# A change to a kernel

A Trainium2 kernel in Tile for eight cores. Each change is traced through the code before it is run; then its result is given, and at the end why.

## The inputs

From the reference program:

~~~python
D_MODEL = 1024
BATCH = 1
SEQ = 512
DEPTH = 2
N_EVEN = (DEPTH + 1) // 2
N_ODD = DEPTH // 2
EPS = 1e-6
ROPE_THETA = 10000.0
Q_BLOCK = 128
MLA_HEADS = 8
MLA_Q_LORA = 384
MLA_KV_LORA = 256
MLA_NOPE = 64
MLA_ROPE = 32
MLA_V = 64
DIFF_HEADS = 4
DIFF_HD = 64
DIFF_V = 2 * DIFF_HD
A_IN = MLA_Q_LORA + MLA_KV_LORA + MLA_ROPE + 2 * DIFF_HEADS * 2 * DIFF_HD + DIFF_HEADS * DIFF_V
A_MIX = MLA_HEADS * MLA_V + DIFF_HEADS * DIFF_V
SSM_HEADS = 8
SSM_HEADDIM = 64
SSM_INNER = SSM_HEADS * SSM_HEADDIM
SSM_GROUPS = 2
SSM_STATE = 128
SSM_CONV = 4
SSM_CHUNK = 128
SSM_CONV_DIM = SSM_INNER + 2 * SSM_GROUPS * SSM_STATE
HG_HEADS = 4
HG_EXPAND = 128
HG_VDIM = 128
HG_KDIM_TOTAL = HG_HEADS * HG_EXPAND
HG_WIDTH = HG_HEADS * HG_VDIM
HG_CHUNK = 64
S_IN = SSM_INNER + SSM_CONV_DIM + SSM_HEADS + 2 * HG_KDIM_TOTAL + 2 * HG_WIDTH
S_MIX = SSM_INNER + HG_WIDTH
D_FF = -(-8 * D_MODEL // (3 * 256)) * 256
kernel_name = 'hybrid_mla_diffattn_ssd_hgrn2_block'
~~~

The reference program's inputs, by name, type and shape, before any split over the cores:

~~~text
x: bfloat16 [1, 512, 1024]
norm_mix: bfloat16 [2, 1024]
norm_ffn: bfloat16 [2, 1024]
norm_final: bfloat16 [1024]
a_w_in: bfloat16 [1, 1024, 2208]
a_q_norm: bfloat16 [1, 384]
a_w_uq: bfloat16 [1, 384, 768]
a_kv_norm: bfloat16 [1, 256]
a_w_ukv: bfloat16 [1, 256, 1024]
a_lq1: bfloat16 [1, 64]
a_lk1: bfloat16 [1, 64]
a_lq2: bfloat16 [1, 64]
a_lk2: bfloat16 [1, 64]
a_subln: bfloat16 [1, 128]
a_w_out: bfloat16 [1, 1024, 1024]
s_w_in: bfloat16 [1, 1024, 3592]
s_conv_w: bfloat16 [1, 4, 1024]
s_conv_b: bfloat16 [1, 1024]
s_dt_bias: bfloat16 [1, 8]
s_a_log: bfloat16 [1, 8]
s_d: bfloat16 [1, 8]
s_norm: bfloat16 [1, 512]
h_g_norm: bfloat16 [1, 128]
h_lower_bound: bfloat16 [2, 512]
s_w_out: bfloat16 [1, 1024, 1024]
ffn_gate: bfloat16 [2, 1024, 2816]
ffn_up: bfloat16 [2, 1024, 2816]
ffn_down: bfloat16 [2, 2816, 1024]
~~~

## The kernel

This version passes the check below. Parts that the changes do not touch are left out, as marked.

~~~python
import contextlib
import numpy as np
import ml_dtypes
import concourse.bass as bass
from concourse import mybir
from concourse.kernels.custom_comms import mesh
A = mybir.AluOpType
F = mybir.ActivationFunctionType
AX = mybir.AxisListType
BF = mybir.dt.bfloat16
FP = mybir.dt.float32
G8 = [list(range(8))]
EPS = 1e-6
def input_shard_spec():
    e = ("core_a", "core_b", "hbm")
    return {
        "x": (None, e, None),
        "s_dt_bias": (None, e),
        "s_a_log": (None, e),
        "s_d": (None, e),
        "ffn_gate": (None, None, e),
        "ffn_up": (None, None, e),
    }
LEV = [64, 32, 16, 8, 4, 2, 1]
# ... lines 25 to 53 left out
    def msk(n):
        return (r // (2 * n) == c // (2 * n)) & (r % (2 * n) < n) & (c % (2 * n) >= n)
# ... lines 56 to 60 left out
def kernel(tc, ins, outs):
    nc = tc.nc
    V, S, Pq, T = nc.vector, nc.scalar, nc.gpsimd, nc.tensor
    D = nc.sync
    pid = nc.sync.partition_id()
    out_flat = outs[0][0]
    with tc.sbuf_pool(name="cst", bufs=1) as cp, tc.sbuf_pool(name="wts", bufs=1) as wp, \
            tc.sbuf_pool(name="act", bufs=1) as ap_, tc.sbuf_pool(name="rot", bufs=2) as rp, \
            tc.psum_pool(name="ps", bufs=5) as pp, tc.psum_pool(name="pt", bufs=2) as pt, \
            tc.psum_pool(name="pw", bufs=1) as pw_:
        def mm(shape=(128, 512)):
            return pp.tile(list(shape), FP, name="mm", tag="mm")
        def trp():
            return pt.tile([128, 512], BF, name="trp", tag="trp")
        SHARE = {"fin0": "E", "fin1": "wuq", "wbig": "E", "TT": "wuq", "u": "qr", "lf": "qs", "th": "hnf", "yt": "cn", "dbg": "hhi", "xd": "cT0",
                 "gt0": "dX", "gt1": "dr", "gt2": "dc", "gt3": "dQ", "kg": "vsnd", "qg": "vrv", "AD": "sndd", "snd1": "sndm",
                 "rc1": "rcvd", "grc": "rcvm", "kt": "hhi2", "pk": "wuq", "bt": "hnf", "bs": "qr", "lfh": "hlo", "lfl": "hTl", "ob": "hhi", "s1": "chi", "yn": "clo",
                 "ksnd": "amb", "qsnd": "qr", "krv": "qs", "qrv": "kt2", "conv1": "dV", "zg": "dK", "ot": "hhi2", "olr": "rs", "od": "AT0", "wro": "cacc0",
                 "conv0": "kt2", "cin0": "cacc0", "seg1": "csq", "seg2": "chi2", "seg3": "cT1", "dd": "krs", "dg0": "hrc0", "dg1": "hrc1", "dg2": "hrc2", "qA": "AT1", "qB": "AT2", "qrs": "AT3", "osq": "csq", "on": "chi2"}
        TSHARE = {"sg": "P", "hm": "PT", "seg": "PT"}
        def act_tile(name, shape, dt=FP):
            return ap_.tile(list(shape), dt, name=name, tag=SHARE.get(name, name))
        def tmp(name, shape, dt=FP, bufs=None):
            return rp.tile(list(shape), dt, name=name, tag=TSHARE.get(name, name), bufs=bufs)
        SYNC = mybir.DependencyInfo(mybir.DependencyClass.Sync, mybir.DependencyReason.DATA)
        stream = []
        NOSYNC = mybir.DependencyInfo(mybir.DependencyClass.NoSync, mybir.DependencyReason.DATA)
        sp_last = [None]
        def ordered(out, in_, gate=None):
            d = D.dma_start(out=out, in_=in_)
            if sp_last[0] is not None:
                tc.add_manual_dep(d.ins, sp_last[0].ins.name, NOSYNC, reason="load order")
            if gate is not None:
                tc.add_manual_dep(d.ins, gate.ins.name, SYNC, reason="load gate")
            sp_last[0] = d
            return d
        def wload(out, in_, gate=None, depth=3):
            d = ordered(out, in_, gate)
            if len(stream) >= depth:
                tc.add_manual_dep(d.ins, stream[-depth].ins.name, SYNC, reason="weight stream")
            stream.append(d)
            return d
        last_trig = [None]
        def xchg(items, stream):
            known = {i.name for i in nc.cur_bb.bb.instructions}
            with contextlib.ExitStack() as st:
                if last_trig[0] is not None:
                    st.enter_context(tc.issue_after(last_trig[0]))
                with tc.collective(replica_groups=G8, shared_outs=[it[0] for it in items], sems=len(items), stream=stream) as cc:
                    for (o_, i_, kind, pat), sem in zip(items, cc.sems):
# ... lines 111 to 114 left out
            if last_trig[0] is not None:
                tc.add_manual_dep(first, last_trig[0].name, NOSYNC, reason="exchange order")
            last_trig[0] = trig
        wz = cp.tile([128, 512], BF, name="wz")
        V.memset(wz[:], 0.0)
        last_warm = [None]
        def warm(n, after=None):
            if not n:
                return
            p = pw_.tile([128, 512], FP, name="warm", tag="warm")
            for _ in range(n):
                if after is None:
                    T.matmul(p[:], lhsT=wz[:, 0:128], rhs=wz[:], start=True, stop=True)
                else:
                    with tc.issue_after(after.ins):
                        last_warm[0] = T.matmul(p[:], lhsT=wz[:, 0:128], rhs=wz[:], start=True, stop=True)
        xb = act_tile("xb", [128, 512], BF)
        S.dma_start(out=xb[0:64, :], in_=ins["x"][0, :, 0:512])
# ... lines 133 to 135 left out
        def load_norm(name, src, q):
            t = cp.tile([128, 512], BF, name="wn_" + name)
            for h in range(2):
                q(out=t[h * 64:(h + 1) * 64, :],
                            in_=src[h * 512:(h + 1) * 512].partition_broadcast(64))
            wnorm[name] = t
        wnorm["m0"] = cp.tile([128, 512], BF, name="wn_m0")
        Pq.dma_start(out=wnorm["m0"][0:64, :], in_=ins["norm_mix"][0][0:512].partition_broadcast(64))
        cd = bf_consts()
        offs, o = {}, 0
# ... lines 146 to 148 left out
        W = o
        arr = np.concatenate(list(cd.values()), 1).astype(ml_dtypes.bfloat16)
        cdram = nc.inline_tensor(arr, name="cbf")
        ct = cp.tile([128, W], BF, name="ct")
        early = offs["mgt"][0]
        def C(name):
            a, n = offs[name]
            return ct[:, a:a + n]
# ... lines 157 to 160 left out
        pairsum = cp.tile([128, 128], FP, name="pairsum")
        D.dma_start(out=pairsum[:], in_=nc.inline_tensor(ps_np, name="pairs")[:])
        D.dma_start(out=wnorm["m0"][64:128, :], in_=ins["norm_mix"][0][512:1024].partition_broadcast(64))
        S.dma_start(out=ct[:, 0:128], in_=cdram[:, 0:128])
        identf = cp.tile([128, 128], FP, name="identf")
        V.tensor_copy(out=identf[:], in_=ct[:, 0:128])
        epst = cp.tile([128, 1], FP, name="epst")
        V.memset(epst[:], EPS)
        wcq = wp.tile([128, 8, 672], BF, name="wcq", tag="win")
        awin = ins["a_w_in"][0].rearrange("(k p) f -> p k f", p=128)
        for kk in range(4):
            D.dma_start(out=wcq[:, 2 * kk:2 * kk + 2, :], in_=awin[:, 2 * kk:2 * kk + 2, 0:672])
        wbig = act_tile("wbig", [128, 4096], BF)
        wd3 = wbig[:, 0:2048].rearrange("p (k f) -> p k f", k=8)
        wukv = wbig[:, 2048:4096].rearrange("p (k f) -> p k f", k=2)
        qnb = cp.tile([128, 384], BF, name="qnb")
        krt = cp.tile([128, 64], FP, name="krt")
        qrt = cp.tile([128, 3, 64], FP, name="qrt")
        wuq = act_tile("wuq", [128, 3, 768], BF)
        lqk = cp.tile([128, 4, 64], BF, name="lqk")
        subln = cp.tile([128, 1], BF, name="subln")
        SC = 96 ** -0.5
# ... lines 183 to 189 left out
        D.dma_start(out=krt[64:128, :], in_=cstok)
        def load_mla(gate):
            def D_(**kw):
                ordered(gate=gate, **kw)
            D_(out=wd3[:, :, 0:64], in_=awin[:, :, bass.ds(pid * 64 + 672, 64)])
            D_(out=wd3[:, :, 64:128], in_=awin[:, :, bass.ds(pid * 64 + 1184, 64)])
# ... lines 196 to 198 left out
            ang16 = (invm[:, None] * np.arange(512, dtype=np.float32)[None, :])
            tabs = np.stack([np.cos(ang16), -np.sin(ang16), np.sin(ang16)], 1) * SC
            tabs = tabs.reshape(16, 3, 8, 64).transpose(2, 0, 1, 3)[:, None].repeat(8, 1).reshape(8, 128, 192)
            D_(out=qrt[:].rearrange("p a b -> p (a b)"),
# ... lines 203 to 207 left out
        def load_gu(l):
            w = wp.tile([128, 2, 8, 352], BF, name="wgu", tag="wgu")
            for j, n in enumerate(("ffn_gate", "ffn_up")):
                v = ins[n][l].rearrange("(k p) f -> p k f", p=128)
                for kk in range(4):
                    wload(w[:, j, 2 * kk:2 * kk + 2, :], v[:, 2 * kk:2 * kk + 2, :])
            return w
        def load_down(l):
            wdn = wp.tile([128, 24, 1024], BF, name="wdn", tag="wdn")
            jobs = []
            dv = ins["ffn_down"][l].rearrange("(r f) n -> f r n", f=352)
            for m in range(3):
                sz = 128 if m < 2 else 96
                for hh in range(8):
                    jobs.append((wdn[0:sz, m * 8 + hh, :], dv[m * 128:m * 128 + sz, hh, :]))
            return wdn, jobs
        pg4, ph2 = pid // 4, pid // 2
        cw = cp.tile([128, 4], BF, name="cw")
        cb = cp.tile([128, 1], BF, name="cb")
        bcoff = 512 + pg4 * 128 + (ph2 % 2) * 256 + (pid % 2) * 64
        sc = cp.tile([128, 3], BF, name="sc")
        hl = cp.tile([128, 2, 128], BF, name="hl")
        snw = cp.tile([128, 8], BF, name="snw")
        def load_params0():
            for j in range(2):
                ordered(out=hl[:, j, :], in_=ins["h_lower_bound"][j, bass.ds(ph2 * 128, 128)].partition_broadcast(128), gate=gate1)
            for j, n in enumerate(("s_dt_bias", "s_a_log", "s_d")):
                ordered(out=sc[:, j:j + 1], in_=ins[n][0].partition_broadcast(128))
            load_norm("f0", ins["norm_ffn"][0], ordered)
        def load_params1():
            cwv = ins["s_conv_w"][0].rearrange("k c -> c k")
            cbv = ins["s_conv_b"][0].unsqueeze(1)
            for p0, src in ((0, pid * 64), (64, bcoff)):
                ordered(out=cw[p0:p0 + 64, :], in_=cwv[bass.ds(src, 64), :])
                ordered(out=cb[p0:p0 + 64, :], in_=cbv[bass.ds(src, 64), :])
        def load_params2():
            def q(out, in_):
                with tc.issue_after(last_trig[0]):
                    Pq.dma_start(out=out, in_=in_)
            load_norm("m1", ins["norm_mix"][1], q)
            load_norm("f1", ins["norm_ffn"][1], q)
            load_norm("fin", ins["norm_final"], q)
            q(out=snw[0:64, :], in_=ins["s_norm"][0].rearrange("(r p) -> p r", p=64))
            gnv = ins["h_g_norm"][0].rearrange("(r p) -> p r", p=64)
            q(out=snw[64:128, 0:2], in_=gnv)
        X = act_tile("X", [128, 512])
# ... lines 254 to 257 left out
        def rms_scale(src, name):
            sq = tmp("nsq", [128, 512], BF)
            ss = tmp("nss", [128, 1])
            S.activation(out=sq[:], in_=src[:], func=F.Square, accum_out=ss[:])
            p = mm()
            last_mm[0] = T.matmul(p[:, 0:1], lhsT=pairsum[:], rhs=ss[:], start=True, stop=True)
            v = tmp("nv", [128, 1])
            S.activation(out=v[:], in_=p[:, 0:1], func=F.Ln, scale=1.0 / 1024, bias=epst[:])
            r = tmp("nr", [128, 1])
            last_r[0] = S.activation(out=r[:], in_=v[:], func=F.Exp, scale=-0.5)
            return r
        def transpose512(src):
            p = trp()
            for c in range(4):
                last_tr[0] = T.transpose(p[:, c * 128:(c + 1) * 128], src[:, c * 128:(c + 1) * 128], C("ident"))
            return p
        def gather_hn(src, scale, wn, dst, fill=0):
# ... lines 275 to 277 left out
            for k in range(2):
                cs = slice(k * 256, (k + 1) * 256)
                V.scalar_tensor_tensor(out=dst[:, cs], in0=src[:, cs], scalar=scale[:], in1=wn[:, cs], op0=A.mult, op1=A.mult)
                p = trp()
                for c in range(2):
                    last_tr[0] = T.transpose(p[:, c * 128:(c + 1) * 128], dst[:, k * 256 + c * 128:k * 256 + (c + 1) * 128], C("ident"))
                last_ht[0] = V.tensor_copy(out=hT[:, cs], in_=p[:, 0:256])
                items.append((ev[k][:], hT[:, cs].rearrange("p (b t) -> p b t", t=64), "repeat", "R p b t -> S p b (R t)"))
            warm(fill, last_tr[0])
            xchg(items, "ag")
            return ev, hT
        KO = [0, 4, 1, 5, 2, 6, 3, 7]
        def hk(hn, b):
            x = (b % 4) * 2 + b // 4
            return hn[x // 4][:, x % 4, :]
        def kb(b):
            h, c = b // 4, b % 4
            return c * 128 + h * 64
        warm(8)
        r = rms_scale(xb, "m0")
        warm(6, last_mm[0])
        hhi = act_tile("hhi", [128, 512], BF)
        hn0, hTi = gather_hn(xb, r, wnorm["m0"], hhi)
# ... lines 301 to 307 left out
        for t, src in enumerate((hTi, hTl)):
            if t:
                for cs in (slice(0, 256), slice(256, 512)):
                    V.tensor_tensor(out=hlo[:, cs], in0=hnf[:, cs], in1=hhi[:, cs], op=A.subtract)
                    p = trp()
                    for c in range(2):
                        T.transpose(p[:, c * 128:(c + 1) * 128], hlo[:, cs][:, c * 128:(c + 1) * 128], C("ident"))
                    S.copy(out=hTl[:, cs], in_=p[:, 0:256])
            for x, b in enumerate(KO if t else range(8)):
                st, sp = (x == 0 and t == 0), (x == 7 and t == 1)
                l = src[:, kb(b):kb(b) + 64]
                T.matmul(pc[0:64, 0:384], lhsT=l, rhs=wcq[:, b, 0:384], start=st, stop=sp)
                lastc = T.matmul(pc[64:128, 0:288], lhsT=l, rhs=wcq[:, b, 384:672], start=st, stop=sp)
        warm(9, lastc)
        csq = act_tile("csq", [128, 384], BF)
        css = act_tile("css", [128, 1])
        S.activation(out=csq[0:64, :], in_=pc[0:64, 0:384], func=F.Square, accum_out=css[0:64, :])
        S.activation(out=csq[64:128, 0:256], in_=pc[64:128, 0:256], func=F.Square, accum_out=css[64:128, :])
# ... lines 326 to 329 left out
        V.tensor_tensor(out=krs[64:128, 0:16], in0=pc[64:128, 272:288], in1=krt[64:128, 32:48], op=A.mult)
        V.tensor_tensor(out=krs[64:128, 16:32], in0=pc[64:128, 256:272], in1=krt[64:128, 48:64], op=A.mult)
        V.tensor_tensor(out=cn[64:128, 256:288], in0=pc[64:128, 256:288], in1=krt[64:128, 0:32], op=A.mult)
        V.tensor_tensor(out=cn[64:128, 256:288], in0=cn[64:128, 256:288], in1=krs[64:128, :], op=A.add)
        V.tensor_copy(out=chi[64:128, 256:288], in_=cn[64:128, 256:288])
        cv = act_tile("cv", [128, 1])
        S.activation(out=cv[0:64, :], in_=css[0:64, :], func=F.Ln, scale=1.0 / 384, bias=epst[0:64, :])
        S.activation(out=cv[64:128, :], in_=css[64:128, :], func=F.Ln, scale=1.0 / 256, bias=epst[64:128, :])
        cr = act_tile("cr", [128, 1])
        S.activation(out=cr[:], in_=cv[:], func=F.Exp, scale=-0.5)
        for dst in (chi, cn):
            V.scalar_tensor_tensor(out=dst[:, 0:256], in0=pc[:, 0:256], scalar=cr[:], in1=qnb[:, 0:256], op0=A.mult, op1=A.mult)
            V.scalar_tensor_tensor(out=dst[0:64, 256:384], in0=pc[0:64, 256:384], scalar=cr[0:64, :], in1=qnb[0:64, 256:384], op0=A.mult, op1=A.mult)
        V.tensor_tensor(out=clo[:, 0:288], in0=cn[:, 0:288], in1=chi[:, 0:288], op=A.subtract)
        V.tensor_tensor(out=clo[0:64, 288:384], in0=cn[0:64, 288:384], in1=chi[0:64, 288:384], op=A.subtract)
        cT = [act_tile("cT%d" % t, [128, 5, 64], BF) for t in range(2)]
        ksnd = act_tile("ksnd", [96, 2, 8, 64], BF)
        def lat(t, src):
            pa, pb = trp(), trp()
            after = lastc if t == 0 else lastq
            for j in range(3):
                with tc.issue_after(after.ins):
                    T.transpose(pa[:, j * 64:(j + 1) * 64], src[0:64, j * 128:(j + 1) * 128], C("ident")[0:64, 0:64])
            for j in range(2):
              with tc.issue_after(after.ins):
                T.transpose(pb[:, j * 64:(j + 1) * 64], src[64:128, j * 128:(j + 1) * 128], C("ident")[64:128, 64:128])
            with tc.issue_after(after.ins):
                T.transpose(pb[64:96, 128:192], src[64:128, 256:288], C("ident")[64:128, 64:128])
            e, e2 = (S.copy, V.tensor_copy) if t == 0 else (V.tensor_copy, S.copy)
            e(out=cT[t][:, 0:3, :], in_=pa[:, 0:192].rearrange("p (a b) -> p a b", b=64))
            e2(out=cT[t][:, 3:5, :], in_=pb[:, 0:128].rearrange("p (a b) -> p a b", b=64))
            e2(out=ksnd[64:96, t, :, :], in_=pb[64:96, 128:192].unsqueeze(1).broadcast_to([32, 8, 64]))
        lat(0, chi)
        pq = mm()
        for b in KO:
            lastq = T.matmul(pq[:], lhsT=wd3[:, b, 0:128], rhs=hk(hn0, b), start=(b == 0), stop=(b == 7))
        dX = act_tile("dX", [128, 512], BF)
        lat(1, clo)
        gate0 = S.copy(out=dX[:], in_=pq[:])
        wro = act_tile("wro", [128, 3, 2, 128], BF)
        for x in range(2):
            with tc.issue_after(last_trig[0]):
                Pq.tensor_copy(out=wro[:, :, x, :].rearrange("p k (h a) -> p k h a", a=16),
                               in_=wuq[:].rearrange("p k (h d) -> p k h d", d=96)[:, :, :, 64 + 16 * x:80 + 16 * x])
        pkv, pqn, pqr = mm(), mm(), mm()
        lkv = [None]
        def kv_mm(t):
            for h in range(8):
                for j in range(2):
                    lkv[0] = T.matmul(pkv[:, h * 64:(h + 1) * 64], lhsT=wukv[:, j, h * 128:(h + 1) * 128], rhs=cT[t][:, 3 + j, :],
                             start=(t + h + j == 0), stop=(t + h + j == 9))
        def q_mm(t):
            for h in range(8):
                for j in range(3):
                    T.matmul(pqn[0:64, h * 64:(h + 1) * 64], lhsT=wuq[:, j, h * 96:h * 96 + 64], rhs=cT[t][:, j, :],
                             start=(t + h + j == 0), stop=(t + h + j == 10))
        def r_mm(t):
            for x in range(2):
                for j in range(3):
                    T.matmul(pqr[:, x * 64:(x + 1) * 64], lhsT=wro[:, j, x, :], rhs=cT[t][:, j, :],
                             start=(t + x + j == 0), stop=(t + x + j == 4))
        for t in range(2):
            with tc.issue_after(lastq.ins):
                kv_mm(t)
        lastkv = lkv[0]
        prot = mm()
        with tc.issue_after(lastkv.ins):
            lastrot = T.matmul(prot[:], lhsT=C("pd"), rhs=dX[:], start=True, stop=True)
        dr = act_tile("dr", [128, 512], BF)
        dc = act_tile("dc", [128, 512], BF)
        V.tensor_tensor(out=dc[:], in0=dX[:], in1=C("cosd"), op=A.mult)
        V.tensor_tensor(out=dr[:], in0=prot[:], in1=C("sind"), op=A.mult)
        dQ = act_tile("dQ", [64, 512], BF)
        V.tensor_tensor(out=dQ[:], in0=dc[0:64, :], in1=dr[0:64, :], op=A.add)
        dK = act_tile("dK", [64, 512], BF)
        dkadd = V.tensor_tensor(out=dK[:], in0=dc[64:128, :], in1=dr[64:128, :], op=A.add)
        for f in (q_mm, r_mm):
            for t in range(2):
                with tc.issue_after(lastrot.ins):
                    f(t)
        h8 = lambda t: t.rearrange("p (s t) -> p s t", t=64)
        S.copy(out=ksnd[0:64, 0], in_=h8(pkv[0:64, :]))
        V.tensor_tensor(out=ksnd[0:64, 1], in0=h8(pkv[0:64, :]), in1=ksnd[0:64, 0], op=A.subtract)
        krv = act_tile("krv", [96, 2, 8, 64], BF)
        qA = act_tile("qA", [128, 2, 64])
        qB = act_tile("qB", [128, 2, 64])
        pr2 = pqr[:, 0:128].rearrange("p (x t) -> p x t", t=64)
        V.tensor_tensor(out=qA[:], in0=pr2, in1=qrt[:, 0:1, :].broadcast_to([128, 2, 64]), op=A.mult)
        V.tensor_tensor(out=qB[:, 0, :], in0=pqr[:, 64:128], in1=qrt[:, 1, :], op=A.mult)
        V.tensor_tensor(out=qB[:, 1, :], in0=pqr[:, 0:64], in1=qrt[:, 2, :], op=A.mult)
        V.tensor_tensor(out=qA[:], in0=qA[:], in1=qB[:], op=A.add)
        qrs = act_tile("qrs", [128, 2, 2, 64], BF)
        V.tensor_copy(out=qrs[:, 0], in_=qA[:])
        gate1 = V.tensor_tensor(out=qrs[:, 1], in0=qA[:], in1=qrs[:, 0], op=A.subtract)
        qrv = act_tile("qrv", [96, 2, 8, 64], BF)
        qsnd = act_tile("qsnd", [64, 2, 8, 64], BF)
        S.activation(out=qsnd[:, 0], in_=h8(pqn[0:64, :]), func=F.Copy, scale=SC)
        V.scalar_tensor_tensor(out=qsnd[:, 1], in0=h8(pqn[0:64, :]), scalar=SC, in1=qsnd[:, 0], op0=A.mult, op1=A.subtract)
        vsnd = act_tile("vsnd", [128, 8, 64], BF)
        S.copy(out=vsnd[64:128], in_=h8(pkv[64:128, :]))
        vrv = act_tile("vrv", [128, 8, 64], BF)
        pat4 = "R p x S t -> S p x R t"
        xchg([(krv[:], ksnd[:], "rearrange", pat4)]
             + [(qrv[0:64], qsnd[:], "rearrange", pat4)]
             + [(qrv[64 + 16 * x:80 + 16 * x], qrs[:, :, x, :], "rearrange", "R (S a) v t -> S a v R t") for x in range(2)]
             + [(vrv[64:128], vsnd[64:128], "rearrange", "R p S t -> S p R t")], "mla")
        load_params2()
        dV = act_tile("dV", [128, 4, 128], BF)
        pvs = []
        def pv_mm(tiles):
            if not pvs:
                pvs.append(mm())
            for i in tiles:
                for b in range(8):
                    T.matmul(pvs[0][:, i * 128:(i + 1) * 128], lhsT=hk(hn0, b)[:, i * 128:(i + 1) * 128], rhs=wd3[:, b, 128:256], start=(b == 0), stop=(b == 7))
        v_ops = {
            0: [lambda: pv_mm((0, 1))],
            1: [lambda: pv_mm((2, 3))],
            2: [lambda: S.copy(out=dV[:], in_=pvs[0][:].rearrange("p (a b) -> p a b", b=128))]}
        lp = act_tile("lp", [128, 2, 64])
        ls = act_tile("ls", [128, 2])
        le = act_tile("le", [128, 2])
        lam = act_tile("lam", [128, 1])
        lneg = act_tile("lneg", [128, 1])
        lc = act_tile("lc", [128, 1])
        lic = act_tile("lic", [128, 1])
        lnl = act_tile("lnl", [128, 1])
        leps = act_tile("leps", [128, 1])
        lthr = act_tile("lthr", [128, 1])
        sub8 = act_tile("sub8", [128, 1])
        lambda_ops = {
            5: [lambda: V.tensor_tensor(out=lp[:, 0, :], in0=lqk[:, 0, :], in1=lqk[:, 1, :], op=A.mult),
                lambda: V.tensor_tensor(out=lp[:, 1, :], in0=lqk[:, 2, :], in1=lqk[:, 3, :], op=A.mult)],
            7: [lambda: V.tensor_reduce(out=ls[:], in_=lp[:], op=A.add, axis=AX.X)],
            8: [lambda: S.activation(out=le[:], in_=ls[:], func=F.Exp)],
            9: [lambda: V.scalar_tensor_tensor(out=lam[:], in0=le[:, 0:1], scalar=0.2, in1=le[:, 1:2], op0=A.add, op1=A.subtract),
                 lambda: V.tensor_scalar(out=sub8[:], in0=subln[:], scalar1=0.8, scalar2=None, op0=A.mult),
                 lambda: V.tensor_scalar(out=lneg[:], in0=lam[:], scalar1=-1.0, scalar2=None, op0=A.mult)],
            10: [lambda: V.tensor_scalar(out=lc[:], in0=lam[:], scalar1=lneg[:], scalar2=1.0, op0=A.max, op1=A.max),
                 lambda: V.reciprocal(out=lic[:], in_=lc[:])],
            11: [lambda: V.tensor_tensor(out=lnl[:], in0=lneg[:], in1=lic[:], op=A.mult),
                 lambda: V.tensor_scalar(out=leps[:], in0=lic[:], scalar1=lic[:], scalar2=EPS, op0=A.mult, op1=A.mult),
                 lambda: V.tensor_scalar(out=lthr[:], in0=lic[:], scalar1=3.4028e38, scalar2=lic[:], op0=A.mult, op1=A.mult)]}
        def attn(terms, Vt, dv, scale, out_t):
            st = {}
            def unit(i):
                n = (i + 1) * 128
                v = {}
                def s_mm():
                    if "O" not in st:
                        st["O"] = mm()
                    v["S"] = Sp = mm()
                    for x, (q, k) in enumerate(terms):
                        T.matmul(Sp[:, 0:n], lhsT=q[:, i * 128:n], rhs=k[:, 0:n], start=(x == 0), stop=False)
                    T.matmul(Sp[:, i * 128:n], lhsT=C("ident"), rhs=C("nmq"), start=False, stop=True)
                def s_max():
                    v["m"] = mx = tmp("mx", [128, 1], bufs=4)
                    with tc.issue_after(gate1.ins):
                        V.tensor_reduce(out=mx[:], in_=v["S"][:, 0:n], op=A.max, axis=AX.X, negate=True)
                    if scale != 1.0:
                        v["m"] = ms = tmp("ms", [128, 1], bufs=4)
                        V.tensor_scalar(out=ms[:], in0=mx[:], scalar1=scale, scalar2=None, op0=A.mult)
                def s_exp():
                    v["P"] = tmp("P", [128, 512], BF, bufs=3)
                    v["l"] = tmp("l", [128, 1], bufs=4)
                    S.activation(out=v["P"][:, 0:n], in_=v["S"][:, 0:n], func=F.Exp, bias=v["m"][:], scale=scale, accum_out=v["l"][:])
                def s_norm():
                    rl = tmp("rl", [128, 1], bufs=4)
                    V.reciprocal(out=rl[:], in_=v["l"][:])
                    V.tensor_scalar(out=v["P"][:, 0:n], in0=v["P"][:, 0:n], scalar1=rl[:], scalar2=None, op0=A.mult)
                def s_tr():
                    v["tp"] = trp()
                    for j in range(i + 1):
                        T.transpose(v["tp"][:, j * 128:(j + 1) * 128], v["P"][:, j * 128:(j + 1) * 128], C("ident"))
                def s_ev():
                    v["PT"] = tmp("PT", [128, 512], BF, bufs=3)
                    S.copy(out=v["PT"][:, 0:n], in_=v["tp"][:, 0:n])
                def s_pv():
                    for j in range(i + 1):
                        st["pe"] = T.matmul(st["O"][0:dv, i * 128:n], lhsT=Vt[:, j, :], rhs=v["PT"][:, j * 128:(j + 1) * 128], start=(j == 0), stop=(j == i))
                def s_out():
                    st["last"] = V.tensor_copy(out=out_t[:, i * 128:n], in_=st["O"][0:dv, i * 128:n])
                return [s_mm, s_max, s_exp, s_norm, s_tr, s_ev, s_pv, s_out]
            return st, [unit(i) for i in (3, 2, 1, 0)]
        mV = act_tile("mV", [128, 4, 64], BF)
        def mla_v():
            pv2 = trp()
            vf = vrv[64:128].rearrange("p r t -> p (r t)")
            for i in range(4):
                T.transpose(pv2[:, i * 64:(i + 1) * 64], vf[:, i * 128:(i + 1) * 128], C("ident")[64:128, 64:128])
            V.tensor_copy(out=mV[:], in_=pv2[:, 0:256].rearrange("p (a b) -> p a b", b=64))
        sndd = act_tile("sndd", [128, 512], BF)
        dst_, dun = attn([(dQ[:], dK[:])], dV, 128, 1.0, sndd[:])
        f2 = lambda t, x: t[:, x].rearrange("p r t -> p (r t)")
        qh, ql, kh, kl = f2(qrv, 0), f2(qrv, 1), f2(krv, 0), f2(krv, 1)
        sndm = act_tile("sndm", [64, 512], BF)
        mst, mun = attn([(qh, kh), (qh, kl), (ql, kh)], mV, 64, 1.0, sndm[:])
        rcvd = act_tile("rcvd", [128, 8, 64], BF)
        rcvm = act_tile("rcvm", [64, 8, 64], BF)
        r2 = rcvd[:].rearrange("p (h m) t -> p m h t", m=2)
        ot = act_tile("ot", [128, 4, 64])
        od = act_tile("od", [128, 4, 64])
        osq = act_tile("osq", [128, 256], BF)
        odf = od[:].rearrange("p a b -> p (a b)")
        olr = act_tile("olr", [128, 256])
        pss = []
        def pss_mm():
            pss.append(mm())
            T.matmul(pss[0][:, 0:256], lhsT=C("ones0"), rhs=osq[:], start=True, stop=True)
        combine_ops = {
            10: [lambda: xchg([(rcvd[:], h8(sndd[:]), "rearrange", "R p S t -> S p R t")], "do")],
            12: [lambda: V.tensor_scalar(out=ot[:], in0=r2[:, 1], scalar1=lnl[:], scalar2=None, op0=A.mult),
                 lambda: V.scalar_tensor_tensor(out=od[:], in0=r2[:, 0], scalar=lic[:], in1=ot[:], op0=A.mult, op1=A.add)],
            13: [lambda: V.tensor_tensor(out=osq[:], in0=odf, in1=odf, op=A.mult)],
            14: [pss_mm]}
        seq = dun + mun
        with tc.manual_schedule(engines={mybir.EngineType.PE, mybir.EngineType.Activation, mybir.EngineType.DVE}):
            for tick in range(8 + 7):
                for stage in (4, 0, 6, 3, 1, 7, 2, 5):
                    u = tick - stage
                    if 0 <= u < 8:
                        if u == 4 and stage == 4:
                            mla_v()
                        seq[u][stage]()
                for op in v_ops.get(tick, []) + lambda_ops.get(tick, []) + combine_ops.get(tick, []):
                    op()
                warm(2 if tick >= 8 else 0)
        mlast = mst["last"]
        xchg([(rcvm[:], h8(sndm[:]), "rearrange", "R p S t -> S p R t")], "mo")
        pss = pss[0]
        S.activation(out=olr[:], in_=pss[:, 0:256], func=F.Ln, scale=1.0 / 128, bias=leps[:])
        oexp = S.activation(out=olr[:], in_=olr[:], func=F.Exp, scale=-0.5)
        V.scalar_tensor_tensor(out=olr[:], in0=pss[:, 0:256], scalar=lthr[:], in1=olr[:], op0=A.is_lt, op1=A.mult)
        on = act_tile("on", [128, 256], BF)
        on_op = V.scalar_tensor_tensor(out=on[:], in0=odf, scalar=sub8[:], in1=olr[:], op0=A.mult, op1=A.mult)
        pres = mm()
        T.matmul(pres[:], lhsT=C("ident"), rhs=xb[:], start=True, stop=False)
        awout = wp.tile([128, 12, 1024], BF, name="awout")
        aov = ins["a_w_out"][0, 512:1024, :].rearrange("(r p) f -> p r f", p=128)
        for kk in range(2):
            wload(awout[:, 8 + 2 * kk:10 + 2 * kk, :], aov[:, 2 * kk:2 * kk + 2, :])
        aov = ins["a_w_out"][0, 0:512, :].rearrange("(r p) f -> p r f", p=64)
        for kk in range(2):
            wload(awout[0:64, 4 * kk:4 * kk + 4, :], aov[:, 4 * kk:4 * kk + 4, :], gate=gate1)
        load_params0()
        gu0 = load_gu(0)
        load_params1()
        wdn0, jobs0 = load_down(0)
        for o_, i_ in jobs0[0:6]:
            wload(o_, i_, gate=mlast)
        ld = act_tile("ld", [128, 128])
        lb = act_tile("lb", [128, 128])
        om = act_tile("om", [128, 128])
        omh = act_tile("omh", [128, 128])
        na = act_tile("na", [128, 1])
        cwf = act_tile("cwf", [128, 4])
        cbf = act_tile("cbf", [128, 1])
        scf = act_tile("scf", [128, 3])
        with tc.issue_after(on_op.ins):
            V.tensor_tensor(out=ld[:], in0=hl[:, 0, :], in1=hl[:, 1, :], op=A.subtract)
        S.activation(out=lb[:], in_=ld[:], func=F.Exp)
        naexp = S.activation(out=na[:], in_=sc[:, 1:2], func=F.Exp)
        tc.add_manual_dep(naexp.ins, oexp.ins.name, mybir.DependencyInfo(mybir.DependencyClass.NoSync, mybir.DependencyReason.DATA), reason="order")
        with tc.issue_after(on_op.ins):
            V.tensor_scalar(out=lb[:], in0=lb[:], scalar1=1.0, scalar2=None, op0=A.add)
            V.reciprocal(out=lb[:], in_=lb[:])
            V.tensor_scalar(out=om[:], in0=lb[:], scalar1=-1.0, scalar2=1.0, op0=A.mult, op1=A.add)
            V.tensor_scalar(out=omh[:], in0=om[:], scalar1=0.5, scalar2=None, op0=A.mult)
            V.tensor_scalar(out=na[:], in0=na[:], scalar1=-1.0, scalar2=None, op0=A.mult)
            V.tensor_copy(out=scf[:], in_=sc[:])
        def own_res(res, lhsT, after):
            p = mm()
            with tc.issue_after(after.ins):
                T.matmul(p[:], lhsT=lhsT, rhs=res[:], start=True, stop=False)
            return p
        xsum = [None]
        def own_mm(p, pairs, fill=3):
            n = len(pairs)
            for x, (l, w) in enumerate(pairs):
                T.matmul(p[0:64, :], lhsT=l, rhs=w[:, 0:512], start=False, stop=(x == n - 1))
                lm = T.matmul(p[64:128, :], lhsT=l, rhs=w[:, 512:1024], start=False, stop=(x == n - 1))
            warm(fill, lm)
            xsum[0] = p
            last_own[0] = lm
        last_own = [None]
        own_mm(pres, [(rcvm[:, rr, :], awout[0:64, rr, :]) for rr in range(8)]
                        + [(on[:, h * 64:(h + 1) * 64], awout[:, 8 + h, :]) for h in range(4)])
        def finish(ob):
            fin = [act_tile("fin%d" % k, [128, 8, 256], BF) for k in range(2)]
            xchg([(fin[k][:], ob[:, k * 256:(k + 1) * 256], "repeat", "R p f -> S p R f") for k in range(2)], "fin")
            ov = out_flat.rearrange("(r t) (h k f) -> h k t r f", t=64, h=2, k=2)
            for k in range(2):
                for h, q in ((0, D), (1, S)):
                    q.dma_start(out=ov[h, k], in_=fin[k][h * 64:(h + 1) * 64])
        keep = [None]
        def norm_gather(name, fill):
            p = xsum[0]
            rr = rms_scale(p, name)
            warm(4, last_mm[0])
            with tc.issue_after(last_r[0].ins):
                S.preload_act_table_set("silu_and_others")
            hb = tmp("hb", [128, 512], BF)
            hn = gather_hn(p, rr, wnorm[name], hb, fill)[0]
            keep[0] = V.tensor_copy(out=X[:], in_=p[:])
            return hn
        def pack(w):
            pk = act_tile("pk", [128, 8, 192], BF)
            for c0, n in ((0, 64), (128, 32)):
                for j in range(2):
                    with tc.issue_after(last_trig[0]):
                        s0 = 256 + c0 // 2
                        Pq.tensor_copy(out=pk[:, :, c0 + j * n:c0 + (j + 1) * n], in_=w[:, j, :, s0:s0 + n])
            return pk
        def ffn(hn, w, pk, wdn):
            pres = own_res(X, identf[:], last_warm[0])
            rc = [act_tile("hrc%d" % m, [128, 8, 64], BF) for m in range(3)]
            hms = [tmp("hm", [128, 512], BF, bufs=3) for _ in range(3)]
            def act_mul(m):
                pg, pu = mm(), mm()
                parts = [(pg, 0, KO[0:4]), (pu, 1, KO[0:4]), (pg, 0, KO[4:8]), (pu, 1, KO[4:8])]
                for p, j, bs in (parts if m == 0 else [(pg, 0, KO), (pu, 1, KO)]):
                    for b in bs:
                        T.matmul(p[:], lhsT=w[:, j, b, m * 128:m * 128 + 128], rhs=hk(hn, b), start=(b == 0), stop=(b == 7))
                sg = tmp("sg", [128, 512], BF, bufs=3)
                S.activation(out=sg[:], in_=pg[:], func=F.Silu)
                V.tensor_tensor(out=hms[m][:], in0=pu[:], in1=sg[:], op=A.mult)
# ... lines 656 to 675 left out
            for m in range(3):
                sz = 128 if m < 2 else 96
                ex.append((rc[m][0:sz], h8(hms[m][0:sz, :]), "rearrange", "R p S t -> S p R t"))
            with tc.issue_after(lsil.ins):
                S.preload_act_table_set("natural_log_exp_and_others")
            xchg(ex, "ffn")
            pairs = []
            for m in range(3):
                sz = 128 if m < 2 else 96
                for q in range(8):
                    pairs.append((rc[m][0:sz, q, :], wdn[0:sz, m * 8 + q, :]))
            own_mm(pres, pairs)
        swin = ins["s_w_in"][0].rearrange("(k p) f -> p k f", p=128)
        w1 = wp.tile([128, 8, 580], BF, name="w1", tag="win")
# ... lines 690 to 692 left out
        swout = wp.tile([128, 12, 1024], BF, name="awout", tag="awout")
# ... lines 694 to 697 left out
        for o_, i_ in jobs0[6:]:
            wload(o_, i_, gate=gate2)
        for dst, src, n in cols[0:5]:
            wload(w1[:, :, dst:dst + n], swin[:, :, bass.ds(src, n)])
        ffn(hn, gu0, pk0, wdn0)
        hn = norm_gather("m1", 9)
        gate2 = last_ht[0]
        for dst, src, n in cols[5:8]:
            wload(w1[:, :, dst:dst + n], swin[:, :, bass.ds(src, n)], gate=gate2)
        half = (early + W) // 2
        wload(ct[:, early:half], cdram[:, early:half])
        wload(ct[:, half:W], cdram[:, half:W])
        gu1 = load_gu(1)
        with tc.issue_after(keep[0].ins):
# ... lines 712 to 714 left out
        def proj(c0, n, p0=0):
            p = mm()
            for b in KO:
                T.matmul(p[p0:p0 + n, :], lhsT=w1[:, b, c0:c0 + n], rhs=hk(hn, b), start=(b == 0), stop=(b == 7))
            return p
# ... lines 720 to 723 left out
        with tc.issue_after(last_trig[0]):
            Pq.memset(cin[:, 0:3], 0.0)
        with tc.issue_after(last_trig[0]):
            for k in range(4):
                Pq.tensor_scalar(out=dg[:, k, :], in0=ident, scalar1=cwf[:, k:k + 1], scalar2=None, op0=A.mult)
            Pq.tensor_scalar(out=dd[:], in0=ident[0:64, 0:64], scalar1=scf[0:64, 2:3], scalar2=None, op0=A.mult)
        th = act_tile("th", [128, 4, 128])
        hv = act_tile("hv", [128, 4, 64], BF)
# ... lines 732 to 755 left out
        def load_swout(j):
            for kk in range(2):
                wload(swout[j * 64:(j + 1) * 64, 4 * kk:4 * kk + 4, :], sov[j][:, 4 * kk:4 * kk + 4, :], gate=gate3)
        nx = act_tile("nx", [128, 4])
        V.tensor_scalar(out=nx[:], in0=dtr[:], scalar1=scf[:, 0:1], scalar2=None, op0=A.add)
        nab = act_tile("nab", [128, 4])
        V.tensor_scalar(out=nab[:], in0=nx[:], scalar1=-1.0, scalar2=None, op0=A.mult)
        V.tensor_tensor(out=nab[:], in0=nab[:], in1=nx[:], op=A.min)
# ... lines 764 to 771 left out
        V.tensor_copy(out=cin[:, 3:515], in_=pxb[:])
# ... lines 773 to 797 left out
        for o_, i_ in jobs1[0:16]:
            wload(o_, i_)
        for h in (slice(0, 2), slice(2, 4)):
            V.tensor_copy(out=lfh[:, h], in_=lf[:, h])
            V.tensor_tensor(out=lfl[:, h], in0=lf[:, h], in1=lfh[:, h], op=A.subtract)
        for h in (slice(0, 2), slice(2, 4)):
            V.tensor_scalar(out=kt[:, h], in0=u[:, h], scalar1=-1.0, scalar2=1.0, op0=A.mult, op1=A.add)
        pk_ = trp()
        for i in range(4):
            T.transpose(pk_[:, i * 128:(i + 1) * 128], kt[:, i, :], ident)
        kg = act_tile("kg", [128, 512], BF)
        V.tensor_copy(out=kg[:], in_=pk_[:])
        dts = act_tile("dts", [128, 4])
        V.scalar_tensor_tensor(out=dts[:], in0=nx[:], scalar=0.0, in1=nab[:], op0=A.max, op1=A.add)
        av = act_tile("av", [128, 4])
        V.tensor_scalar(out=av[:], in0=dts[:], scalar1=na[:], scalar2=None, op0=A.mult)
        ahb = act_tile("ahb", [128, 4], BF)
        V.tensor_copy(out=ahb[:], in_=av[:])
        ah = act_tile("ah", [128, 2, 4])
        V.tensor_copy(out=ah[:, 0, :], in_=ahb[:])
        V.tensor_tensor(out=ah[:, 1, :], in0=av[:], in1=ah[:, 0, :], op=A.subtract)
        q4 = qg[:].rearrange("p (i l) -> p i l", i=4)
        k4 = kg[:].rearrange("p (i l) -> p i l", i=4)
        E = act_tile("E", [128, 9, 4, 128], BF)
        TT = act_tile("TT", [128, 9, 4, 128], BF)
        KS = act_tile("KS", [128, 3, 128], BF)
        AT = [act_tile("AT%d" % j, [128, 512 - j * 128], BF) for j in range(3)]
        AD = act_tile("AD", [128, 4, 128], BF)
        r4 = lambda t: t[:].rearrange("p (a b) -> p a b", b=128)
        def sel_mask(name):
            return C(name).bitcast(mybir.dt.uint16).unsqueeze(1).broadcast_to([128, 4, 128])
        lv0 = offs["lv64"][0]
        def level(x):
            p = mm()
            for i in range(4):
                for t, lt in enumerate((lfh, lfl)):
                    T.matmul(p[:, i * 128:(i + 1) * 128], lhsT=lt[:, i, :], rhs=ct[:, lv0 + x * 128:lv0 + (x + 1) * 128], start=(t == 0), stop=(t == 1))
            return S.activation(out=E[:, x], in_=r4(p), func=F.Exp)
        def halves(x, n):
            b3 = lambda t: t.rearrange("p i (b two n) -> p i b two n", two=2, n=n)
            ev, tv, qv, kv = b3(E[:, x]), b3(TT[:, x]), b3(q4), b3(k4)
            V.tensor_tensor(out=tv[:, :, :, 1, :], in0=ev[:, :, :, 1, :], in1=qv[:, :, :, 1, :], op=A.mult)
            V.tensor_tensor(out=tv[:, :, :, 0, :], in0=ev[:, :, :, 0, :], in1=kv[:, :, :, 0, :], op=A.mult)
        lastexp = [None]
        def score(x, n):
            p = mm()
            for i in range(4):
                T.matmul(p[:, i * 128:(i + 1) * 128], lhsT=TT[:, x, i, :], rhs=TT[:, x, i, :], start=True, stop=True)
            V.copy_predicated(out=AD[:], mask=sel_mask("mk%d" % n), data=r4(p))
        def cross(j):
            p = mm()
            for i in range(j + 1, 4):
                T.matmul(p[:, (i - j - 1) * 128:(i - j) * 128], lhsT=crossk[(j, i)], rhs=TT[:, 7, i, :], start=True, stop=True)
            S.copy(out=AT[j][:, 128:512 - j * 128], in_=p[:, 0:384 - j * 128])
        amb = act_tile("amb", [128, 2, 2, 4, 128], BF)
        am, ab_ = amb[:, 0], amb[:, 1]
        segs = [act_tile("seg%d" % j, [128, 512 - j * 128], BF) for j in range(4)]
        def seg_ops(t, eng):
            for i in range(4):
                eng.tensor_scalar(out=am[:, t, i, :], in0=C("mgt"), scalar1=ah[:, t, i:i + 1], scalar2=None, op0=A.mult)
                if i:
                    eng.tensor_scalar(out=ab_[:, t, i, :], in0=C("ones"), scalar1=ah[:, t, i:i + 1], scalar2=None, op0=A.mult)
        def seg(j):
            n = 512 - j * 128
            pd_ = mm()
            first = True
            for m in range(j, 4):
                for t in range(2):
                    l = am[:, t, j, :] if m == j else ab_[:, t, m, :]
                    T.matmul(pd_[:, (m - j) * 128:n], lhsT=l, rhs=C("cm")[:, 0:512 - m * 128], start=first, stop=False)
                    first = False
            T.matmul(pd_[:, 0:128], lhsT=ident, rhs=C("nmk"), start=False, stop=True)
            return S.activation(out=segs[j][:], in_=pd_[:, 0:n], func=F.Exp)
        seg_ops(0, V)
        seg_ops(1, Pq)
        level(3)
        halves(3, 8)
        level(8)
        Pq.tensor_tensor(out=TT[:, 8, 0:3], in0=E[:, 8, 0:3], in1=k4[:, 0:3], op=A.mult)
        p = mm()
        for i in range(4):
            T.matmul(p[:, i * 128:(i + 1) * 128], lhsT=kg[:, i * 128:(i + 1) * 128], rhs=qg[:, i * 128:(i + 1) * 128], start=True, stop=True)
        V.tensor_tensor(out=AD[:], in0=r4(p), in1=ident.unsqueeze(1).broadcast_to([128, 4, 128]), op=A.mult)
        level(4)
        halves(4, 4)
        level(7)
        tot = act_tile("tot", [128, 4])
        Pq.tensor_copy(out=tot[:, 1:3].unsqueeze(2), in_=E[:, 7, 1:3, 127:128])
        Pq.tensor_scalar(out=KS[:, 0, :], in0=TT[:, 8, 0, :], scalar1=tot[:, 1:2], scalar2=None, op0=A.mult)
        Pq.tensor_tensor(out=TT[:, 7, 1:4], in0=E[:, 7, 1:4], in1=q4[:, 1:4], op=A.mult)
        Pq.tensor_scalar(out=KS[:, 1, :], in0=KS[:, 0, :], scalar1=tot[:, 2:3], scalar2=None, op0=A.mult)
        Pq.tensor_scalar(out=KS[:, 2, :], in0=TT[:, 8, 1, :], scalar1=tot[:, 2:3], scalar2=None, op0=A.mult)
        crossk = {(0, 1): TT[:, 8, 0, :], (0, 2): KS[:, 0, :], (0, 3): KS[:, 1, :], (1, 2): TT[:, 8, 1, :], (1, 3): KS[:, 2, :], (2, 3): TT[:, 8, 2, :]}
        score(3, 8)
# ... lines 892 to 909 left out
        def ssd_score(j):
            n = 512 - j * 128
            pcb = mm()
            T.matmul(pcb[:, 0:n], lhsT=Bc[:, j * 128:(j + 1) * 128], rhs=Cc[:, j * 128:512], start=True, stop=True)
            gt = act_tile("gt%d" % j, [128, 512], BF)
            V.tensor_tensor(out=gt[:, 0:n], in0=pcb[:, 0:n], in1=segs[j][:], op=A.mult)
            gts.append(gt)
        px = trp()
        for i in range(4):
            T.transpose(px[:, i * 64:(i + 1) * 64], xs[0:64, i * 128:(i + 1) * 128], ident[0:64, 0:64])
        ssd_score(0)
        V.tensor_tensor(out=xd[:], in0=px[:, 0:256].rearrange("p (a b) -> p a b", b=64), in1=dts[:].unsqueeze(2).broadcast_to([128, 4, 64]), op=A.mult)
        pA = mm()
        for i in range(4):
            T.matmul(pA[:, i * 128:(i + 1) * 128], lhsT=TT[:, 0, i, :], rhs=TT[:, 0, i, :], start=True, stop=True)
            for x, n in ((1, 32), (2, 16)):
                for b in range(64 // n):
                    s0 = b * 2 * n
                    T.matmul(pA[s0:s0 + n, i * 128 + s0 + n:i * 128 + s0 + 2 * n], lhsT=TT[:, x, i, s0:s0 + n], rhs=TT[:, x, i, s0 + n:s0 + 2 * n], start=True, stop=True, tile_position=(0, s0))
        V.copy_predicated(out=AD[:], mask=sel_mask("mbig"), data=r4(pA))
        seg(2)
# ... lines 931 to 938 left out
        YO = mm()
        T.matmul(YO[0:64, :], lhsT=dd[:], rhs=xs[0:64, :], start=True, stop=False)
        HO = mm()
        for j in range(4):
# ... lines 943 to 950 left out
        for j in range(4):
            n = 512 - j * 128
            yl = T.matmul(YO[0:64, j * 128:512], lhsT=xd[:, j, :], rhs=gts[j][:, 0:n], start=False, stop=(j == 3))
        warm(4, yl)
        V.tensor_tensor(out=snd1[0:64, :], in0=YO[0:64, :], in1=zg[0:64, :], op=A.mult)
        xchg([(grc[64:128], h8(zg[64:128, :]), "rearrange", "R p S t -> S p R t"),
              (rc1[64:128], h8(snd1[64:128, :]), "rearrange", "R p S t -> S p R t"),
              (rc1[0:64], h8(snd1[0:64, :]), "rearrange", "R p S t -> S p R t")], "mo")
        pk1 = pack(gu1)
        s1 = act_tile("s1", [128, 8, 64], BF)
# ... lines 961 to 963 left out
        for p0, ng, pat, cnt in ((64, 4, "p (g r) t -> p r g t", 2), (0, 2, "p (g r) t -> p r g t", 4)):
            P_ = slice(p0, p0 + 64)
# ... lines 966 to 976 left out
            else:
                warm(4, nl)
            S.activation(out=rs[P_, 0:ng, :], in_=ps_[P_, 0:ng * 64].rearrange("p (a b) -> p a b", b=64), func=F.Ln, scale=1.0 / (64 * cnt), bias=epst[P_, :])
            lastrs = S.activation(out=rs[P_, 0:ng, :], in_=rs[P_, 0:ng, :], func=F.Exp, scale=-0.5)
# ... lines 981 to 983 left out
            for r_ in range(cnt):
                yv = yn[P_].rearrange(pat, g=ng)[:, r_]
                def fin_(yv=yv, r_=rs[P_, 0:ng, :]):
                    V.tensor_tensor(out=yv, in0=yv, in1=r_, op=A.mult)
                if p0:
                    later.append(fin_)
                else:
                    fin_()
# ... lines 992 to 994 left out
        for o_, i_ in jobs1[16:]:
            wload(o_, i_, gate=gate4)
        ffn(hn, gu1, pk1, wdn1)
        rr = rms_scale(xsum[0], "fin")
# ... lines 999 to 1004 left out
~~~

## The check

Each version is built for the chip and then run in the instruction-level simulator with its race detector on. The run must end, and the outputs must be finite and agree with the reference within bounds. A version can fail by a data race, a semaphore race, a deadlock, NaN or inf, wrong values, a read of memory that it has not written, or a refusal by the build. The simulator fills memory that was never written with NaN and refuses most reads of bytes that still belong to an earlier tile. Tile gives a tile its slot at its first write; tiles of one tag take their slots in the order in which the code first writes them, while other ready work may be reordered; a deadlock over slots is found when the kernel is built.

## Change 1, to the kernel above

~~~diff
--- before.py
+++ after.py
@@ -424,7 +424,7 @@
         qrv = act_tile("qrv", [96, 2, 8, 64], BF)
         qsnd = act_tile("qsnd", [64, 2, 8, 64], BF)
         S.activation(out=qsnd[:, 0], in_=h8(pqn[0:64, :]), func=F.Copy, scale=SC)
-        V.scalar_tensor_tensor(out=qsnd[:, 1], in0=h8(pqn[0:64, :]), scalar=SC, in1=qsnd[:, 0], op0=A.mult, op1=A.subtract)
+        Pq.scalar_tensor_tensor(out=qsnd[:, 1], in0=h8(pqn[0:64, :]), scalar=SC, in1=qsnd[:, 0], op0=A.mult, op1=A.subtract)
         vsnd = act_tile("vsnd", [128, 8, 64], BF)
         S.copy(out=vsnd[64:128], in_=h8(pkv[64:128, :]))
         vrv = act_tile("vrv", [128, 8, 64], BF)
~~~

### Trace

1. The diff has one hunk with one changed line. The op that writes `qsnd[:, 1]` moves from `V.scalar_tensor_tensor` to `Pq.scalar_tensor_tensor`, that is, from `nc.vector` to `nc.gpsimd`. Operands: out `qsnd[:, 1]`, SBUF bf16, 64 partitions x 8 x 64; in0 `h8(pqn[0:64, :])`, fp32; scalar `SC`, an immediate; in1 `qsnd[:, 0]`, SBUF bf16. Tags touched: `qr` (from `SHARE["qsnd"]`) and the PSUM tag `mm`. No shape, index or pool changes.

2. Where does `pqn` live? The line is `pkv, pqn, pqr = mm(), mm(), mm()`, and `mm` returns `pp.tile(list(shape), FP, name="mm", tag="mm")`. The pool is opened by `tc.psum_pool(name="ps", bufs=5)`. A tile of [128, 512] fp32 is 2048 bytes per partition, one whole PSUM bank. `h8` is `t.rearrange("p (s t) -> p s t", t=64)`, a view only: [64, 512] becomes [64, 8, 64] on the same bank. So in0 of the changed op is a PSUM operand, with no copy into SBUF in between.

3. Does anything rebind `pqn` to an SBUF tile before the changed line? Its printed uses are the matmul output in `q_mm` (`T.matmul(pqn[0:64, h * 64:(h + 1) * 64], ...)`), the ScalarE read `S.activation(out=qsnd[:, 0], in_=h8(pqn[0:64, :]), func=F.Copy, scale=SC)`, and the changed line. The matmul output confirms PSUM, since TensorE has no other destination. These lines are contiguous in the print from the allocation to the change, so no omitted line can intervene.

4. May GpSimd read that operand? The Trainium skill's PSUM page says GpSimd can neither read nor write PSUM, and that any GpSimd op with a PSUM operand fails the compiler back end's BIR verifier with "GPSIMD Instructions cannot access PSUM". The engine is fixed by the explicit `Pq`; this is not an `nc.any` op that could be routed elsewhere. The operand is therefore illegal on the first and only emission of this instruction, whatever the schedule.

5. Do other GpSimd calls in the kernel show a PSUM operand being taken? `Pq.tensor_copy(out=wro..., in_=wuq...)` reads act-pool SBUF. `Pq.tensor_tensor(out=TT[:, 8, 0:3], in0=E[:, 8, 0:3], in1=k4[:, 0:3], ...)` uses `E`, `TT` and `kg`, all SBUF. `seg_ops(1, Pq)` reads `ct` through `C("mgt")` and `C("ones")` plus `ah`, all SBUF. `pack` reads the weight tile `w`. Every printed `Pq` compute op stays in SBUF; the changed line alone names a PSUM tile.

6. Would the remaining operands stand? `qsnd[:, 0]` is written by the preceding `S.activation` before it is read as in1, and Tile would derive that edge by tile access. The output bytes are the same 64 partitions x 512 bf16, and `xchg` reads all of `qsnd` afterwards through `(qrv[0:64], qsnd[:], "rearrange", pat4)`. The arithmetic, `pqn * SC - qsnd[:, 0]`, is unchanged, giving the low part of the split. No bytes are left unwritten and no value changes, were the op to run.

7. Could ordering on the Pool queue fail earlier? The `wro` copies sit under `tc.issue_after(last_trig[0])`, ahead of the exchange "mla", and the moved op falls between them and that exchange. Its inputs come from PE and ACT work: `q_mm` depends on `wuq` and `cT`, not on the result of the "mla" exchange. The trigger needs `qsnd`, and the moved op precedes it in code order, so no cycle appears in the printed lines. Part of `xchg` is left out and is not needed for this.

8. Could the simulator meet a different fault before the operand rule matters? A wrong value or a race needs an instruction that executes; the illegal PSUM operand is a static property of the instruction, known from the tile's memory space while the kernel is being built. It stands ahead of any run-time effect and is certain on every schedule. The forecast is a refusal by the build at the `Pq.scalar_tensor_tensor` line, because in0 is a PSUM bank that GpSimd cannot reach.

Verdict before the run: the build refuses it (chance of passing: 2 in 100).

### Result

The version was refused by the build.

~~~text
ValueError: I-453: Engine Pool is invalid for TensorScalarPtr instruction. Must be DVE. A scalar_tensor_tensor runs only on the Vector engine (DVE), and the compiler refuses the program. Use nc.vector.scalar_tensor_tensor
~~~

## Trying a fix

The message refuses the instruction itself: `scalar_tensor_tensor`, there called TensorScalarPtr, runs only on DVE, and the changed line issues it from `Pq`. The trace forecast a refusal for the PSUM operand `pqn`; the message names the opcode instead, so both must be cured, since renaming the call leaves `h8(pqn[0:64, :])` in a bank GpSimd cannot read. Pool needs a plain two-input subtract on SBUF data. ScalarE can write `pqn * SC` in fp32, [64, 8, 64], 2048 bytes per partition. Tag `hnf` suits it: `hnf` is last read, in the printed lines, by the `hlo` subtracts, and the slot already holds `th`, [128, 4, 128] fp32, also 2048 bytes, written much later. The other printed `Pq` calls are copies, memsets, `tensor_scalar` and `tensor_tensor`, so none repeats the slip.

~~~diff
--- before.py
+++ after.py
@@ -425,5 +425,7 @@
         qsnd = act_tile("qsnd", [64, 2, 8, 64], BF)
         S.activation(out=qsnd[:, 0], in_=h8(pqn[0:64, :]), func=F.Copy, scale=SC)
-        Pq.scalar_tensor_tensor(out=qsnd[:, 1], in0=h8(pqn[0:64, :]), scalar=SC, in1=qsnd[:, 0], op0=A.mult, op1=A.subtract)
+        qf = ap_.tile([64, 8, 64], FP, name="qf", tag="hnf")
+        S.activation(out=qf[:], in_=h8(pqn[0:64, :]), func=F.Copy, scale=SC)
+        Pq.tensor_tensor(out=qsnd[:, 1], in0=qf[:], in1=qsnd[:, 0], op=A.subtract)
         vsnd = act_tile("vsnd", [128, 8, 64], BF)
         S.copy(out=vsnd[64:128], in_=h8(pkv[64:128, :]))
~~~

Pool now runs `tensor_tensor`, which the kernel already issues there, on two SBUF operands, and the split keeps its arithmetic. The new tile adds no SBUF if `hnf` is, as is likely, an act tile of 2048 bytes. Remaining risks are a left-out late reader of `hnf`, which could tie up the slot, and the mixed fp32 and bf16 inputs on Pool. Both are small: Tile orders the slot, and Pool should convert its inputs. Chance of passing: 87 in 100.

The patched version passed the check.

The run confirms that Pool takes this fp32 and bf16 `tensor_tensor`, and that `qf` fits under tag `hnf`, whose allocation the try took from left-out lines; it was not run on a chip. The patch cures the fault. The multiply moves to ScalarE, which reads `pqn` twice; VectorE could also fill `qf`. The try's list of `Pq` calls omits the DMAs: `Pq.dma_start(out=wnorm["m0"]...)` and the `Pq.dma_start` in `load_params2`.

## Why change 1 failed

The rule that decides the case comes from the message: Pool has no `scalar_tensor_tensor`, wherever its operands lie. Apart from it, the Trainium skill's PSUM page bars GpSimd from PSUM, and `pqn` comes from `mm()`; whether the build would have reported that too was not run. Before the change `V` kept both rules: VectorE has the op and may read one tensor input from PSUM.

The trace in hindsight. The forecast of a refusal was right, but by a cause the message does not name. Step 8 is false where it says the refusal comes "because in0 is a PSUM bank that GpSimd cannot reach". The PSUM rule of step 4 is sound, and the patched version keeps it, since Pool reads `qf` and `qsnd[:, 0]`, both in SBUF. Step 5 compared only the memory of the other `Pq` operands; comparing op names would have shown that none is a `scalar_tensor_tensor`. Step 7's ordering was not tested for the failing version, which was never built; in the patched version a Pool op in that place ran to the end.

To carry over. When an op moves from `nc.vector` to `nc.gpsimd`, check first that Pool has that instruction at all (`scalar_tensor_tensor` is Vector only), then separately that no operand is in PSUM.
